# A change to a kernel

A Trainium2 kernel in raw Bass. Each change is traced through the code before it is run; then its result is given, and at the end why.

## The inputs

From the reference program:

~~~python
D_MODEL = 1024
BATCH = 1
SEQ = 512
DEPTH = 1
DEC_BATCH = 8
DEC_SEQ = 8
PAST_LEN = 4096
PAGE_SIZE = 128
D_LRU = D_MODEL // 2
D_RET = D_MODEL - D_LRU
N_LRU_BLOCKS = 8
LRU_BLOCK = D_LRU // N_LRU_BLOCKS
CONV_W = 4
LRU_C = 8.0
N_RET_HEADS = 4
RET_DK = D_RET // N_RET_HEADS
RET_DV = D_RET // N_RET_HEADS
D_QK = N_RET_HEADS * RET_DK
RET_CHUNK = 128
ROPE_BASE = 10000.0
D_IN_PROJ = 2 * D_LRU + 2 * D_QK + 2 * D_RET
SPLITS = (D_LRU, 2 * D_LRU, 2 * D_LRU + D_QK, 2 * D_LRU + 2 * D_QK, 2 * D_LRU + 2 * D_QK + D_RET)
N_EXPERT_GROUPS = 4
EXPERTS_PER_GROUP = 4
N_EXPERTS = N_EXPERT_GROUPS * EXPERTS_PER_GROUP
TOP_K_IN_GROUP = 2
D_EXPERT = 256
NORM_EPS = 1e-6
GN_EPS = 1e-5
kernel_name = 'hymba_rglru_retention_hmoe_step'
F32 = jnp.float32
~~~

The reference program's inputs, by name, type and shape:

~~~text
x_prompt: float32 [1, 512, 1024]
x_sample: float32 [8, 8, 1024]
state_conv: float32 [1, 8, 3, 512]
state_lru: float32 [1, 8, 512]
state_ret: float32 [1, 8, 4, 128, 128]
c_prompt: float32 [1, 1024]
c_sample: float32 [8, 1024]
w_mod: float32 [1, 1024, 6144]
b_mod: float32 [1, 6144]
norm_pre_mix: float32 [1, 1024]
norm_post_mix: float32 [1, 1024]
norm_pre_ffn: float32 [1, 1024]
norm_post_ffn: float32 [1, 1024]
w_in: float32 [1, 1024, 3072]
conv_w: float32 [1, 4, 512]
conv_b: float32 [1, 512]
w_rgate: float32 [1, 8, 64, 64]
b_rgate: float32 [1, 8, 64]
w_igate: float32 [1, 8, 64, 64]
b_igate: float32 [1, 8, 64]
lru_lambda: float32 [1, 512]
ret_gn_w: float32 [1, 512]
w_out: float32 [1, 1024, 1024]
w_router_group: float32 [1, 1024, 4]
b_router_group: float32 [1, 4]
w_router_expert: float32 [1, 1024, 16]
b_router_expert: float32 [1, 16]
w_exp_gate: float32 [1, 16, 1024, 256]
w_exp_up: float32 [1, 16, 1024, 256]
w_exp_down: float32 [1, 16, 256, 1024]
~~~

## The kernel

This version passes the check below. Parts that the changes do not touch are left out, as marked.

~~~python
import math
from contextlib import ExitStack
import numpy as np
import concourse.bass as bass
from concourse import mybir
ALU = mybir.AluOpType
ACT = mybir.ActivationFunctionType
AX = mybir.AxisListType
F32 = mybir.dt.float32
F16 = mybir.dt.float16
I32 = mybir.dt.int32
U32 = mybir.dt.uint32
P = 128
D = 1024
SEQ = 512
DB, DT = 8, 8
NS = DB * DT
NTOK = SEQ + NS
KT = D // P
DL = 512
MT = DL // P
CONVW = 4
NH = 4
DK = 128
PAST = 4096
NE = 16
# ... lines 27 to 29 left out
FT = FE // P
NORM_EPS = 1e-6
GN_EPS = 1e-5
# ... lines 33 to 39 stand in the diff
SLOT = 2048
LOG_G = [math.log1p(-(2.0 ** (-5.0 - h))) for h in range(NH)]
GAMMA_CHUNK = [math.exp(P * g) for g in LOG_G]
GAMMA_STEP = [math.exp(DT * g) for g in LOG_G]
C_ID = 0
C_MP = C_ID + P
C_MS = C_MP + P
C_COS = C_MS + NS
C_SIN = C_COS + TILES * 64
C_DQ = C_SIN + TILES * 64
C_DK = C_DQ + 2 * NH
C_BM = C_DK + 2 * NH
C_REV = C_BM + DB
C_TRI = C_REV + NG
C_IOTA = C_TRI + P
# ... lines 55 to 61 stand in the diff
    c = np.zeros((P, NCONST), np.float32)
    i = np.arange(P)
    c[:, C_ID:C_ID + P] = np.eye(P)
    c[:, C_MP:C_MP + P] = i[:, None] <= i[None, :]
    s = np.arange(NS)
    same = (s[:, None] // DT) == (s[None, :] // DT)
    c[:NS, C_MS:C_MS + NS] = same & (s[:, None] <= s[None, :])
    half = DK // 2
    inv = np.float32(10000.0) ** (-np.arange(half, dtype=np.float32) / np.float32(half))
    for t in range(TILES):
        pos = (t * P + i if t < TILES - 1 else PAST + i % DT).astype(np.float32)
# ... lines 73 to 75 left out
    for h in range(NH):
        c[:, C_DQ + h] = np.exp((i + 1) * LOG_G[h]) * DK ** -0.5
        c[:, C_DQ + NH + h] = np.exp((i % DT + 1) * LOG_G[h]) * DK ** -0.5
        c[:, C_DK + h] = np.exp(-(i + 1) * LOG_G[h])
        c[:, C_DK + NH + h] = np.exp(-(i % DT + 1) * LOG_G[h])
    for b in range(DB):
        c[b * DT:(b + 1) * DT, C_BM + b] = 1.0
    c[:, C_REV:C_REV + NG] = NG - np.arange(NG)
    c[:, C_TRI:C_TRI + P] = i[:, None] < i[None, :]
    c[:, C_IOTA:C_IOTA + P] = 1 + i
    for t in range(TILES):
# ... lines 87 to 97 stand in the diff
        out += [("wg", e, 0), ("wu", e, 0), ("wd", e, 0)]
# ... lines 99 to 108 stand in the diff
def place_pieces():
    held = [(-1 + s * 0.01, None) for s in range(SLOTS)]
    uses = [0] * SLOTS
    slot, before, nth = {}, {}, {}
# ... lines 113 to 119 left out
def build(nc, x_prompt, x_sample, state_conv, state_lru, state_ret, c_prompt, c_sample, w_mod, b_mod,
# ... lines 121 to 125 left out
    slot, before, nth = place_pieces()
    with ExitStack() as ctx:
        def sb(name, shape, dt=F32):
            return ctx.enter_context(nc.sbuf_tensor(name, shape, dt))
        def sem(name):
            return ctx.enter_context(nc.semaphore(name))
        mod_rows_dram = nc.dram_tensor("mod_rows_dram", (1 + DB, 6 * D), F32, kind="Internal").ap()
        u2_dram = nc.dram_tensor("u2_dram", (NTOK, D), F32, kind="Internal").ap()
        slots_dram = nc.dram_tensor("slots_dram", (NE * P, D), F32, kind="Internal").ap()
        bank = [ctx.enter_context(nc.psum_tensor(f"bank{i}", [P, 512], F32)) for i in range(8)]
        x = sb("x", [P, TILES, D])
        uT = sb("uT", [P, KT, NTOK])
# ... lines 138 to 146 stand in the diff
        brt = sb("brt", [P, NG + NE])
        ss = sb("ss", [P, 4, TILES, 2])
        softp = sb("softp", [P, 8, MT])
        gst = sb("gst", [P, NH, 6])
        gmv = sb("gmv", [P, NH, 2])
        grs = sb("grs", [P, NH])
        tails = sb("tails", [P, MT, 36])
        logit = sb("logit", [P, TILES, NG + NE])
        gates = sb("gates", [P, TILES, NE])
        tri = sb("tri", [P, P], F16)
        ones = sb("ones", [P, P], F16)
# ... lines 158 to 160 left out
        slot_tok = sb("slot_tok", [P, NE], U32)
        tok_slot = sb("tok_slot", [P, 2, TILES], U32)
        tailrow = sb("tailrow", [36, DL])
        rtb = sb("rtb", [P, 168])
        eps = sb("eps", [P, 2])
        arena = sb("arena", [P, 14336])
        def region(at, *dims):
            v = arena[:, at:at + int(np.prod(dims))]
            if len(dims) == 2:
                v = v.rearrange("p (a b) -> p a b", b=dims[1])
# ... lines 171 to 186 stand in the diff
        s0 = [region(0, DB, DK), region(1024, DB, DK)]
        vblk = region(2048, DB, DK)
        tab = {n: region(8192 + i * D, D)
               for i, n in enumerate(("g1p", "g1s", "a2p", "a2s", "s2p", "s2s"))}
        tab["g2p"], tab["g2s"] = tab["a2p"], tab["a2s"]
        t1 = region(3072, D)
        u2 = [region(4096, D), region(5120, D)]
        junk = region(6144, D)
        Y = region(0, TILES, D)
        hb = [region(5120 + i * FE, FE) for i in range(2)]
# ... lines 197 to 209 left out
        oh = [region(13200 + i * TILES * NE, TILES, NE) for i in range(2)]
        rank, rank1, place = (region(13200 + i * TILES * NE, TILES, NE) for i in range(2, 5))
        count1 = region(13600, 1)
        gcol = region(13640, TILES, 1)
        slotf = region(13616, TILES)
        ident = con[:, C_ID:C_ID + P]
        cosv = con[:, C_COS:C_COS + TILES * 64].rearrange("p (t d) -> p t d", d=64)
        sinv = con[:, C_SIN:C_SIN + TILES * 64].rearrange("p (t d) -> p t d", d=64)
# ... lines 218 to 227 stand in the diff
        s_misc = sem("s_misc")
        landed = [sem(f"landed{i}") for i in range(SLOTS)]
# ... lines 230 to 232 left out
        s_setupT = sem("s_setupT")
        s_rowsT = sem("s_rowsT")
# ... lines 235 to 242 stand in the diff
        s_xre = sem("s_xre")
        s_yge = sem("s_yge")
# ... lines 245 to 253 left out
        s_lru = sem("s_lru")
        s_h = sem("s_h")
        s_hy = sem("s_hy")
# ... lines 257 to 346 left out
        s_act = sem("s_act")
        s_pool = sem("s_pool")
# ... lines 349 to 356 stand in the diff
                used[p] = (s_out, TILES)
            elif kind in ("wg", "wu"):
                used[p] = (s_in, a + 1)
            else:
                used[p] = (s_down, a + 1)
# ... lines 362 to 365 left out
        def weights(eng, piece):
            eng.wait_ge(landed[slot[piece]], 16 * nth[piece])
            return ring[:, slot[piece], :]
        def spread(eng, parts, done):
            for name, k in parts:
                eng.dma_start(tab[name + "p"], mod_rows_dram[0:1, k * D:(k + 1) * D]
                              .to_broadcast([P, D])).then_inc(done, 16)
                for b in range(DB):
                    eng.dma_start(tab[name + "s"][b * DT:(b + 1) * DT, :],
                                  mod_rows_dram[1 + b:2 + b, k * D:(k + 1) * D]
                                  .to_broadcast([DT, D])).then_inc(done, 16)
# ... lines 377 to 381 left out
        def _(sp):
            def load(p):
                kind, a, b = p
# ... lines 385 to 391 stand in the diff
                    src = w[0, b * 4 * P:(b + 1) * 4 * P, a * 512:(a + 1) * 512].rearrange(
                        "(k p) n -> p k n", p=P)
                    dst = dst.rearrange("p (k n) -> p k n", n=512)
                elif kind == "wd":
                    src = w_exp_down[0, a].rearrange("(k p) n -> p k n", p=P)
                    dst = dst.rearrange("p (k n) -> p k n", n=D)
                else:
                    w = w_exp_gate if kind == "wg" else w_exp_up
# ... lines 400 to 417 stand in the diff
            with sp.If(overflow(sp)):
                for p in early:
                    sp.wait_ge(landed[slot[p]], 16 * nth[p])
                with sp.Fori(0, NE) as e:
                    sp.wait_ge(s_y, e * TILES + 1)
                    for j, (w, n) in enumerate(((w_exp_gate, FE), (w_exp_up, FE), (w_exp_down, D))):
                        sp.dma_start(ring[:, j, :].rearrange("p (k n) -> p k n", n=n),
                                     w[0, bass.ds(e, 1)].rearrange("a (k p) n -> p (a k) n", p=P))\
                            .then_inc(s_fw, 16)
            with sp.Else():
                for p in late:
# ... lines 429 to 458 stand in the diff
            pool.dma_start(wrt[:, :, NG:], w_router_expert[0].rearrange("(k p) n -> p k n", p=P))\
                .then_inc(s_misc, 16)
# ... lines 461 to 470 stand in the diff
            spread(pool, (("g1", 2), ("s2", 3), ("a2", 4)), s_tab)
            pool.wait_ge(s_tail, 1)
# ... lines 473 to 537 left out
        def _(pe):
            def mm(out, lhsT, rhs, first, last):
# ... lines 540 to 603 stand in the diff
                    for a in range(2):
                        q = slice(64 * a, 64 * a + 64)
                        mm(bank[5 + gi][q, :], wgate[q, gi, m, :], xc[m % 2][q, 0:SEQ], True, True)
                    for a in range(2):
                        q = slice(64 * a, 64 * a + 64)
# ... lines 609 to 638 stand in the diff
                last = turn(bank[7][0:36, m * P:(m + 1) * P], tails[:, m, :])
            last.then_inc(s_tailT, 1)
            def project(t, c):
                w = [weights(pe, ("in", 2 + c, h)).rearrange("p (k n) -> p k n", n=512)
# ... lines 643 to 649 stand in the diff
                    last = mm(bank[c][0:n, :], uT[:, k, t * P:t * P + n], w[k // 4][:, k % 4, :],
                              k == 0, k == KT - 1)
                last.then_inc(s_proj, 1)
            def turn_qk(t):
# ... lines 654 to 660 stand in the diff
                    pe.wait_ge(s_st, t)
                for b, src in ((4, qr), (5, kr[t % 2])):
                    for h in range(NH):
                        last = turn(bank[b][:, h * P:h * P + n], src[0:n, h * P:(h + 1) * P])
# ... lines 665 to 698 left out
            def sample_outputs():
# ... lines 700 to 703 left out
                for h in range(NH):
# ... lines 705 to 708 left out
                    for b in range(DB):
                        q0 = h * P + b * DT
# ... lines 711 to 739 left out
            def out_proj(t):
# ... lines 741 to 746 left out
                for c in range(2):
                    for k in range(KT):
                        w = weights(pe, ("out", c, k // 4)).rearrange("p (k n) -> p k n", n=512)
                        src = hy[:, k] if k < MT else outbT[:, k - MT]
# ... lines 751 to 880 left out
                expert_out(NE - 1)
        @block.scalar
# ... lines 883 to 911 stand in the diff
                smp = b[:, 3 + SEQ:].rearrange("p (b t) -> p b t", t=3 + DT)
# ... lines 913 to 919 stand in the diff
                  ACT.Copy, s_act)
                f(smp[:, :, 0:3], stT[:, m, 0:24].rearrange("p (b t) -> p b t", t=3),
                  ACT.Copy, s_xre)
            def sigmoids(m):
                act.wait_ge(s_gate, m + 1)
                if m >= 1:
                    act.wait_ge(s_lru, m)
                for gi, buf in ((0, R), (1, I)):
                    f(buf[:, 0:SEQ], bank[5 + gi][:], ACT.Sigmoid, s_act,
                      bias=parT[:, m, 5 + gi:6 + gi])
                    f(buf[:, SEQ:], bank[7][:, gi * NS:(gi + 1) * NS], ACT.Sigmoid, s_sig,
                      bias=parT[:, m, 5 + gi:6 + gi])
                act.wait_ge(s_sig, 2 * m + 2)
                if m == 0:
                    act.wait_ge(s_spout, 1)
                f(R, R, ACT.Tanh, s_tanh, scale=softp[:, 7, m:m + 1])
# ... lines 936 to 961 stand in the diff
                n = rows(t)
                kind = NH * (t == TILES - 1)
                act.wait_ge(s_proj, 4 * t + c + 1)
                if c < 2:
                    dst, col = ((qs, C_DQ), (ks, C_DK))[c]
                    act.wait_ge(s_rot, 2 * t - 1 + c) if t else None
                    for h in range(NH):
                        f(dst[0:n, h * P:(h + 1) * P], bank[c][0:n, h * P:(h + 1) * P], ACT.Copy,
                          s_act if h < NH - 1 else s_pe,
                          scale=con[0:n, col + kind + h:col + kind + h + 1])
# ... lines 972 to 1011 left out
            def square_m(t):
# ... lines 1013 to 1018 left out
                f(ss[0:n, 1, t, 1:2], ss[0:n, 1, t, 1:2], ACT.Identity, s_msum, scale=1.0 / D,
                  bias=eps[0:n, 0:1])
                act.wait_ge(s_msum, t + 1)
                f(ss[0:n, 1, t, 0:1], ss[0:n, 1, t, 0:1], ACT.Sqrt, s_mrms, scale=1.0 / D,
                  bias=ss[0:n, 1, t, 1:2])
            def square_x(t):
# ... lines 1025 to 1028 left out
                f(ss[0:n, 2, t, 0:1], ss[0:n, 2, t, 0:1], ACT.Sqrt, s_x1rms, scale=1.0 / D,
                  bias=eps[0:n, 0:1])
# ... lines 1031 to 1099 left out
            def store_y(t):
                act.wait_ge(s_fin, t + 1)
                dst = (y_prompt[0, t * P:(t + 1) * P, :] if t < TILES - 1
                       else y_sample.rearrange("b t d -> (b t) d"))
                act.dma_start(dst, x[0:rows(t), t, :]).then_inc(s_yout, 16)
            for t in range(TILES):
# ... lines 1106 to 1111 left out
                f(ss[0:n, 3, t, 0:1], ss[0:n, 3, t, 0:1], ACT.Sqrt, s_frms, scale=1.0 / D,
                  bias=eps[0:n, 0:1])
# ... lines 1114 to 1118 left out
        def _(dve):
            v = nc.vector
            count = [0]
            def link(ins):
# ... lines 1123 to 1131 stand in the diff
            dve.wait_ge(s_xrms, 1)
            link(v.reciprocal(ss[:, 0, :, 0], ss[:, 0, :, 0]))
            for t in range(TILES):
# ... lines 1135 to 1140 stand in the diff
            link(v.tensor_scalar(softp[:, 4], softp[:, 2], -1.0, None, ALU.add))
            link(v.tensor_scalar(softp[:, 5], softp[:, 4], 0.0, None, ALU.is_equal))
            link(v.tensor_tensor(out=softp[:, 4], in0=softp[:, 4], in1=softp[:, 5], op=ALU.add))
            link(v.reciprocal(softp[:, 4], softp[:, 4]))
            dve.wait_ge(s_spln, 1)
            link(v.tensor_tensor(out=softp[:, 3], in0=softp[:, 3], in1=softp[:, 5], op=ALU.add))
            link(v.tensor_tensor(out=softp[:, 3], in0=softp[:, 3], in1=softp[:, 4], op=ALU.mult))
            link(v.tensor_tensor(out=softp[:, 3], in0=softp[:, 3], in1=softp[:, 1], op=ALU.mult))
# ... lines 1149 to 1190 stand in the diff
                v.tensor_copy(tails[:, m, 3:27].rearrange("p (b t) -> p b t", t=3), smp[:, :, DT:])\
                    .then_inc(s_tl, 1)
                v.tensor_scalar(o[:, 0:SEQ], b[:, 0:SEQ], parT[:, m, 0:1], parT[:, m, 4:5],
                                ALU.mult, ALU.add)
                link(v.tensor_scalar(osm, smp[:, :, 0:DT], parT[:, m, 0:1], parT[:, m, 4:5],
                                     ALU.mult, ALU.add))
                for j in range(1, CONVW):
                    v.scalar_tensor_tensor(out=o[:, 0:SEQ], in0=b[:, j:j + SEQ],
                                           scalar=parT[:, m, j:j + 1], in1=o[:, 0:SEQ],
                                           op0=ALU.mult, op1=ALU.add)
# ... lines 1201 to 1203 left out
                    link(last) if j < CONVW - 1 else last.then_inc(s_conv, 1)
            def rg_lru(m):
# ... lines 1206 to 1218 left out
                I0 = I[:, SEQ:].rearrange("p (b t) -> p b t", t=DT)[:, :, 0]
                link(v.tensor_tensor(out=Q[:, 0:DB], in0=A0, in1=stT[:, m, 24:32], op=ALU.mult))
                link(v.tensor_tensor(out=I0, in0=I0, in1=Q[:, 0:DB], op=ALU.add))
                link(v.tensor_scalar(A0, A0, 0.0, None, ALU.mult))
                v.tensor_tensor_scan(hy[:, m], A, I, 0.0, ALU.mult, ALU.add).then_inc(s_lru, 1)
                dve.wait_ge(s_lru, m + 1)
                v.tensor_copy(tails[:, m, 27:28], hy[:, m, SEQ - 1:SEQ]).then_inc(s_tl, 1)
                v.tensor_copy(tails[:, m, 28:36],
                              hy[:, m, SEQ:].rearrange("p (b t) -> p b t", t=DT)[:, :, DT - 1])\
                    .then_inc(s_h, 1)
# ... lines 1229 to 1235 stand in the diff
            rg_lru(0)
# ... lines 1237 to 1249 stand in the diff
                halves = lambda r: r[0:n].rearrange("p (h z d) -> p h z d", z=2, d=64)
                cs = cosv[0:n, t][:, None, :].to_broadcast([n, 2 * NH, 64])
                sn = sinv[0:n, t][:, None, :].to_broadcast([n, NH, 64])
# ... lines 1253 to 1268 left out
                v.tensor_tensor(out=halves(dst)[:, :, 1], in0=halves(dst)[:, :, 1],
                                in1=halves(tB)[:, :, 1], op=ALU.add).then_inc(s_rot, 1)
# ... lines 1271 to 1280 left out
            def advance(t):
                dve.wait_ge(s_kv, t + 1)
                dve.wait_ge(s_o, t + 1)
                if t == 0:
                    src = bank[5]
                else:
                    link(v.tensor_tensor(out=tS, in0=S, in1=bank[5][:], op=ALU.add))
                    src = tS
# ... lines 1289 to 1320 left out
            def sample_states():
                for h in range(NH):
                    dve.wait_ge(s_cross, h + 1)
                    for n in range(2):
                        part = s0[h % 2][:, 4 * n:4 * n + 4, :].rearrange("p b e -> p (b e)")
# ... lines 1326 to 1345 left out
            def after_mixer(t):
# ... lines 1347 to 1369 left out
                v.tensor_tensor(out=u2[t % 2][0:n], in0=u2[t % 2][0:n],
                                in1=tab["s2" + tag(t)][0:n], op=ALU.add).then_inc(s_u2, 1)
            def take_logits(t):
                n = rows(t)
                dve.wait_ge(s_rtr, t + 1)
                v.tensor_tensor(out=logit[0:n, t], in0=bank[6][0:n, 0:NG + NE], in1=brt[0:n],
                                op=ALU.add).then_inc(s_lg, 1)
            v.tensor_copy(tri[:], con[:, C_TRI:C_TRI + P]).then_inc(s_half, 1)
            v.memset(ones[:], 1.0).then_inc(s_half, 1)
            v.tensor_copy(tok[:], con[:, C_TOK:C_TOK + TILES]).then_inc(s_half, 1)
            v.memset(logit[:], 0.0).then_inc(s_tl, 1)
            dve.wait_ge(s_tl, 3 * MT + 1)
# ... lines 1382 to 1417 left out
            v.tensor_tensor(out=sel[:], in0=oh[0], in1=oh[1], op=ALU.add).then_inc(s_rsel, 1)
# ... lines 1419 to 1430 left out
            with dve.If(overflow(dve)):
# ... lines 1432 to 1436 left out
                v.tensor_tensor(out=gates[:], in0=oh[0], in1=oh[1], op=ALU.add).then_inc(s_fb, 1)
# ... lines 1438 to 1461 left out
            with dve.Else():
# ... lines 1463 to 1472 left out
                v.tensor_tensor(out=place, in0=ranks, in1=con[:, None, C_BASE:C_BASE + NE]
                                .to_broadcast([P, TILES, NE]), op=ALU.add).then_inc(s_hit0, 1)
# ... lines 1475 to 1521 left out
                for t in range(TILES):
# ... lines 1523 to 1526 left out
                    v.scalar_tensor_tensor(out=Y[0:n, t], in0=og[t % 2][1][0:n],
                                           scalar=rm2[0:n, t:t + 1], in1=Y[0:n, t], op0=ALU.mult,
                                           op1=ALU.add).then_inc(s_f, 1)
# ... lines 1530 to 1563 left out
~~~

## The check

Each version is built for the chip and then run in the instruction-level simulator with its race detector on. The run must end, and the outputs must be finite and agree with the reference within bounds. A version can fail by a data race, a semaphore race, a deadlock, NaN or inf, wrong values, a read of memory that it has not written, or a refusal by the build. The simulator fills memory that was never written with NaN and refuses most reads of bytes that still belong to an earlier tile. The race detector takes semaphore waits and drains, with what follows from them, as order. Queue order serves between TensorE's matmuls and transposes, except in the row-tile case below; on another engine it does not order a compute instruction's write after an earlier compute instruction's read, whatever the distance. It also counts as data races, when nothing orders them, two engines on one PSUM bank and 32-partition quadrant, reads included; two matmuls from different row tiles of one tiling mode into one bank and quadrant; and two Pool instructions in which different Q7 cores both read or both write the same 16 partitions, the cores being counted from each operand's start partition. A wait on an engine's compute instruction covers its earlier compute instructions. Most reads of SBUF or PSUM bytes last written under another tensor's name are refused, padding included.

## Change 1, to the kernel above

~~~diff
--- before.py
+++ after.py
@@ -33,7 +33,7 @@
 TILES = SEQ // P + 1
 SROWS = NS
 XRW = 3 + SEQ + DB * (3 + DT)
-NMOD = 3
+NMOD = 2
 SLOTS = 9
 CAPACITY = P
 AHEAD = 3
@@ -55,7 +55,8 @@
 C_TOK = C_IOTA + P
 C_VALID = C_TOK + TILES
 C_BASE = C_VALID + TILES
-NCONST = C_BASE + NE
+C_SUM = C_BASE + NE
+NCONST = C_SUM + 32
 def rows(t):
     return P if t < TILES - 1 else SROWS
 def shape_constants():
@@ -87,11 +88,12 @@
         c[:, C_TOK + t] = t * P + i
         c[:, C_VALID + t] = i < rows(t)
     c[:, C_BASE:C_BASE + NE] = P * np.arange(NE)
+    c[:, C_SUM:C_SUM + 32] = i[:, None] % 32 == np.arange(32)[None, :]
     return c
 def weight_pieces():
-    out = [("mod", 0, k) for k in range(KT)]
-    out += [("in", 0, 0), ("in", 0, 1)] + [("mod", 1, k) for k in range(KT)]
-    out += [("in", 1, 0), ("in", 1, 1)] + [("mod", 2, k) for k in range(KT)]
+    out = [("scale", 0, i) for i in range(4)] + [("in", 0, 0)]
+    out += [("scale", 1, i) for i in range(4)] + [("in", 0, 1)]
+    out += [("in", 1, 0), ("in", 1, 1)] + [("mod", g, k) for g in (1, 2) for k in range(KT)]
     out += [("in", c, h) for c in range(2, 6) for h in range(2)]
     out += [("out", n, h) for n in range(2) for h in range(2)]
     for e in range(NE):
@@ -99,10 +101,12 @@
     return out
 def used_up(piece):
     kind, a, b = piece
+    if kind == "scale":
+        return 4 * a + b
     if kind == "mod":
-        return {0: 0, 1: 10, 2: 30}[a] + b
+        return 1 + 10 * a + b
     if kind == "in":
-        return {0: 15.5, 1: 35.5}.get(a, 50 + a)
+        return {0: 10, 1: 29.5}.get(a, 50 + a)
     if kind == "out":
         return 60
     return 70 + a + (1.5 if kind == "wd" else 0)
@@ -138,9 +142,9 @@
         ring = sb("ring", [P, SLOTS, SLOT])
         hy = sb("hy", [P, MT, NTOK])
         outbT = sb("outbT", [P, NH, NTOK])
-        rowsT = sb("rowsT", [P, 416])
+        rowsT = sb("rowsT", [P, 440])
         con = sb("con", [P, NCONST])
-        modT = sb("modT", [P, 4, 4, 32])
+        scaleT = sb("scaleT", [P, 2, KT, 16])
         wgate = sb("wgate", [P, 2, MT, 64])
         gnw = sb("gnw", [P, DL])
         wrt = sb("wrt", [P, KT, NG + NE])
@@ -171,16 +175,16 @@
             return v
         xn = region(0, TILES, D)
         bm = region(5120, NMOD, 512)
-        nm = region(6656, NMOD, 512)
+        nm = region(6144, NMOD, 512)
+        part = region(7168, 2, 512)
         crow = hy[0:32, 0:2, :].rearrange("p a b -> p (a b)")[:, 0:D]
+        brow = hy[0:24, 0:2, :].rearrange("p a b -> p (a b)")[:, D:D + P]
         par = hy[0:8, 2, 0:DL]
         srow = hy[0:32, 3, 0:DL]
         xr = [region(8192 + i * XRW, XRW) for i in range(2)]
         xc = [region(9408 + i * NTOK, NTOK) for i in range(2)]
-        ge = [region(10560 + i * NTOK, NTOK) for i in range(2)]
-        R, I, Q = (region(11712 + i * NTOK, NTOK) for i in range(3))
-        A = region(13440, NTOK)
-        Z = ge[1]
+        ge = [region(i * NTOK, NTOK) for i in range(MT)]
+        R, I, Q, A, Z = (region(10560 + i * NTOK, NTOK) for i in range(5))
         qs, ks, tB, tS, kr1, vv1, gg1, kr0, vv0, gg0, qr, S, qT, kT, sm, ob = (
             region(i * 512, 512) for i in range(16))
         kr, vv, gg = [kr0, kr1], [vv0, vv1], [gg0, gg1]
@@ -218,10 +222,13 @@
         cT = rowsT[:, 0:256].rearrange("p (k r) -> p k r", r=32)
         parT = rowsT[:, 256:288].rearrange("p (m r) -> p m r", r=8)
         stT = rowsT[:, 288:416].rearrange("p (m r) -> p m r", r=32)
+        biasT = rowsT[:, 416:440].rearrange("p (j k) -> p j k", k=KT)
         s_c = sem("s_c")
         s_zero = sem("s_zero")
-        s_x = sem("s_x")
+        s_xt = [sem(f"s_xt{t}") for t in range(TILES)]
+        s_id = sem("s_id")
         s_con = sem("s_con")
+        s_clear = sem("s_clear")
         s_par = sem("s_par")
         s_bm = sem("s_bm")
         s_wg = sem("s_wg")
@@ -235,8 +242,13 @@
         s_uTp = sem("s_uTp")
         s_mod = sem("s_mod")
         s_modrow = sem("s_modrow")
-        s_modTp = sem("s_modTp")
-        s_modT = sem("s_modT")
+        s_scale = sem("s_scale")
+        s_parta = sem("s_parta")
+        s_partd = sem("s_partd")
+        s_scaleT = sem("s_scaleT")
+        s_scaled = sem("s_scaled")
+        s_rawa = sem("s_rawa")
+        s_rawd = sem("s_rawd")
         s_uTa = sem("s_uTa")
         s_uTd = sem("s_uTd")
         s_xr = sem("s_xr")
@@ -349,8 +361,10 @@
         used = {}
         for p in weight_pieces():
             kind, a, b = p
-            if kind == "mod":
-                used[p] = (s_mod, KT * a + b + 1)
+            if kind == "scale":
+                used[p] = (s_scale, 4 * a + b + 1)
+            elif kind == "mod":
+                used[p] = (s_mod, KT * (a - 1) + b + 1)
             elif kind == "in":
                 used[p] = (s_xr, MT * (a + 1)) if a < 2 else (s_proj, 4 * (TILES - 1) + a - 1)
             elif kind == "out":
@@ -385,7 +399,12 @@
                 if before[p] is not None:
                     sp.wait_ge(*used[before[p]])
                 dst = ring[:, slot[p], :]
-                if kind == "mod":
+                if kind == "scale":
+                    c0 = (1 - b // 2) * D + a * 512
+                    src = w_mod[0, (b % 2) * 4 * P:(b % 2 + 1) * 4 * P, c0:c0 + 512].rearrange(
+                        "(k p) n -> p k n", p=P)
+                    dst = dst.rearrange("p (k n) -> p k n", n=512)
+                elif kind == "mod":
                     src = w_mod[0, b * P:(b + 1) * P, a * 2048:(a + 1) * 2048]
                 elif kind in ("in", "out"):
                     w = w_in if kind == "in" else w_out
@@ -400,18 +419,6 @@
                     src = w[0, a].rearrange("(k p) n -> p k n", p=P)
                     dst = dst.rearrange("p (k n) -> p k n", n=FE)
                 sp.dma_start(dst, src).then_inc(landed[slot[p]], 16)
-            sp.wait_ge(s_zero, 1)
-            sp.dma_start(crow[0:1, :], c_prompt).then_inc(s_c, 16)
-            sp.dma_start(crow[1:1 + DB, :], c_sample).then_inc(s_c, 16)
-            for r in range(CONVW):
-                sp.dma_start(par[r:r + 1, :], conv_w[0, r:r + 1, :]).then_inc(s_par, 16)
-            sp.dma_start(par[4:5, :], conv_b).then_inc(s_par, 16)
-            sp.dma_start(par[5:6, :], b_rgate.rearrange("a n k -> a (n k)")).then_inc(s_par, 16)
-            sp.dma_start(par[6:7, :], b_igate.rearrange("a n k -> a (n k)")).then_inc(s_par, 16)
-            sp.dma_start(par[7:8, :], lru_lambda).then_inc(s_par, 16)
-            sp.dma_start(srow[0:24, :], state_conv.rearrange("a b w c -> (a b w) c"))\
-                .then_inc(s_par, 16)
-            sp.dma_start(srow[24:32, :], state_lru[0]).then_inc(s_par, 16)
             for p in weight_pieces():
                 if p not in late:
                     load(p)
@@ -429,30 +436,35 @@
                     load(p)
         @block.gpsimd
         def _(pool):
-            pool.memset(hy[0:32, 0:2, :], 0.0).then_inc(s_zero, 1)
-            pool.memset(ss[:], 1.0).then_inc(s_zero, 1)
-            pool.memset(eps[:, 0:1], NORM_EPS).then_inc(s_zero, 1)
-            pool.memset(eps[:, 1:2], GN_EPS).then_inc(s_zero, 1)
-            for i in range(2):
-                pool.memset(xr[i][:, 0:3], 0.0).then_inc(s_zero, 1)
-            pool.wait_ge(s_zero, 6)
-            pool.memset(nm[0:64, 0, :], 1.0).then_inc(s_zero, 1)
-            pool.wait_ge(s_zero, 7)
-            pool.memset(nm[64:128, 1, :], 1.0).then_inc(s_zero, 1)
-            for j in range(4):
-                pool.dma_start(bm[32 * j:32 * j + 32, :, :],
-                               b_mod.rearrange("a (g j n) -> a g j n", g=NMOD, j=4)[:, :, j, :]
-                               .to_broadcast([32, NMOD, 512])).then_inc(s_bm, 16)
-            for gq, j0, w in ((0, 2, norm_pre_mix), (1, 0, norm_post_mix), (2, 0, norm_pre_ffn),
-                              (2, 2, norm_post_ffn)):
-                for j in range(2):
-                    q0 = 32 * (j0 + j)
-                    pool.dma_start(nm[q0:q0 + 32, gq, :], w[0:1, j * 512:(j + 1) * 512]
-                                   .to_broadcast([32, 512])).then_inc(s_bm, 16)
+            for r in range(CONVW):
+                pool.dma_start(par[r:r + 1, :], conv_w[0, r:r + 1, :]).then_inc(s_par, 16)
+            pool.dma_start(par[4:5, :], conv_b).then_inc(s_par, 16)
+            pool.dma_start(par[5:6, :], b_rgate.rearrange("a n k -> a (n k)")).then_inc(s_par, 16)
+            pool.dma_start(par[6:7, :], b_igate.rearrange("a n k -> a (n k)")).then_inc(s_par, 16)
+            pool.dma_start(par[7:8, :], lru_lambda).then_inc(s_par, 16)
+            pool.dma_start(srow[0:24, :], state_conv.rearrange("a b w c -> (a b w) c"))\
+                .then_inc(s_par, 16)
+            pool.dma_start(srow[24:32, :], state_lru[0]).then_inc(s_par, 16)
+            pool.dma_start(brow[0:16, :], b_mod[0, 0:2 * D].rearrange("(r n) -> r n", n=P))\
+                .then_inc(s_par, 16)
+            pool.dma_start(brow[16:24, :], norm_pre_mix[0].rearrange("(r n) -> r n", n=P))\
+                .then_inc(s_par, 16)
+            pool.wait_ge(s_scale, 4)
             for gi, w in enumerate((w_rgate, w_igate)):
                 wv = w[0].rearrange("(m a) j k -> a j m k", a=2)
                 for a in range(2):
                     pool.dma_start(wgate[64 * a:64 * a + 64, gi, :, :], wv[a]).then_inc(s_wg, 16)
+            pool.wait_ge(s_scale, 8)
+            pool.wait_ge(s_clear, 3)
+            for j in range(4):
+                pool.dma_start(bm[32 * j:32 * j + 32, :, :],
+                               b_mod.rearrange("a (g j n) -> a g j n", g=NMOD + 1, j=4)[:, 1:, j, :]
+                               .to_broadcast([32, NMOD, 512])).then_inc(s_bm, 16)
+            for gq, j0, w in ((1, 0, norm_post_mix), (2, 0, norm_pre_ffn), (2, 2, norm_post_ffn)):
+                for j in range(2):
+                    q0 = 32 * (j0 + j)
+                    pool.dma_start(nm[q0:q0 + 32, gq - 1, :], w[0:1, j * 512:(j + 1) * 512]
+                                   .to_broadcast([32, 512])).then_inc(s_bm, 16)
             pool.dma_start(gnw[:], ret_gn_w.to_broadcast([P, DL])).then_inc(s_misc, 16)
             pool.dma_start(wrt[:, :, 0:NG], w_router_group[0].rearrange("(k p) n -> p k n", p=P))\
                 .then_inc(s_misc, 16)
@@ -461,10 +473,10 @@
             pool.dma_start(brt[:, 0:NG], b_router_group.to_broadcast([P, NG])).then_inc(s_misc, 16)
             pool.dma_start(brt[:, NG:], b_router_expert.to_broadcast([P, NE])).then_inc(s_misc, 16)
             for gq in (1, 2):
-                pool.wait_ge(s_modrow, gq + 1)
+                pool.wait_ge(s_modrow, gq)
                 for j in range(4):
                     c0 = gq * 2048 + j * 512
-                    pool.dma_start(mod_rows_dram[:, c0:c0 + 512], bm[32 * j:32 * j + 1 + DB, gq, :])\
+                    pool.dma_start(mod_rows_dram[:, c0:c0 + 512], bm[32 * j:32 * j + 1 + DB, gq - 1, :])\
                         .then_inc(s_modst, 16)
             pool.wait_ge(s_modst, 16 * 8)
             pool.wait_ge(s_hy, MT)
@@ -540,64 +552,96 @@
                 return nc.tensor.matmul(out, lhsT, rhs, start=first, stop=last)
             def turn(out, src):
                 return nc.tensor.transpose(out, src, ident[0:src.shape[0], 0:src.shape[0]])
-            pe.wait_ge(s_con, 16)
+            pe.wait_ge(s_id, 16)
             pe.wait_ge(s_silu, 1)
-            pe.wait_ge(s_par, 16 * 10)
             for k in range(KT):
                 turn(bank[0][:, 32 * k:32 * k + 32], crow[:, k * P:(k + 1) * P])
+            pe.wait_ge(s_par, 16 * 12)
             for m in range(MT):
                 turn(bank[0][:, 256 + 8 * m:264 + 8 * m], par[:, m * P:(m + 1) * P])
             for m in range(MT):
-                last = turn(bank[0][:, 288 + 32 * m:320 + 32 * m], srow[:, m * P:(m + 1) * P])
-            last.then_inc(s_setupT, 1)
-            def turn_x(k, b):
+                turn(bank[0][:, 288 + 32 * m:320 + 32 * m], srow[:, m * P:(m + 1) * P])
+            turn(bank[0][:, 416:440], brow).then_inc(s_setupT, 1)
+            def turn_x(k):
                 for t in range(TILES - 1):
-                    last = turn(bank[b][:, t * P:(t + 1) * P], xn[:, t, k * P:(k + 1) * P])
+                    last = turn(bank[2 + k % 6][:, t * P:(t + 1) * P], xn[:, t, k * P:(k + 1) * P])
                 last.then_inc(s_uTp, 1)
             pe.wait_ge(s_xn, TILES)
-            for k in range(7):
-                turn_x(k, k + 1)
-            def mod_step(gq, k, b):
+            for k in range(6):
+                turn_x(k)
+            pe.wait_ge(s_rawa, 1)
+            turn_x(6)
+            pe.wait_ge(s_rawd, 1)
+            turn_x(7)
+            pe.wait_ge(s_rawa, 2)
+            for k in range(KT):
+                last = turn(bank[4][:, k * NS:(k + 1) * NS], xn[0:NS, TILES - 1, k * P:(k + 1) * P])
+            last.then_inc(s_uTp, 1)
+            def scale_part(h, i):
+                w = weights(pe, ("scale", h, i)).rearrange("p (k n) -> p k n", n=512)
+                if h == 0 and i == 0:
+                    pe.wait_ge(s_rowsT, 1)
+                if h == 1 and i == 0:
+                    pe.wait_ge(s_scaled, 1)
+                for g in range(4):
+                    last = mm(bank[i // 2][32 * g:32 * g + 32, :], cT[:, 4 * (i % 2) + g, :],
+                              w[:, g, :], i % 2 == 0, i % 2 == 1)
+                last.then_inc(s_scale, 1)
+            def scale_sum(h):
+                pe.wait_ge(s_con, 16)
+                for j, done in ((0, s_parta), (1, s_partd)):
+                    pe.wait_ge(done, h + 1)
+                    for k in range(4):
+                        last = mm(bank[j][:, 32 * k:32 * k + 32], part[:, j, k * P:(k + 1) * P],
+                                  con[:, C_SUM:C_SUM + 32], True, True)
+                last.then_inc(s_scaleT, 1)
+            half = NTOK // 2
+            def input_mm(c, m, h, b, n):
+                w = weights(pe, ("in", c, h)).rearrange("p (k n) -> p k n", n=512)
+                for k in range(4 * h, 4 * h + 4):
+                    last = mm(bank[b + n][:, 0:half], w[:, k % 4, m * P:(m + 1) * P],
+                              uT[:, k, n * half:(n + 1) * half], k == 0, k == KT - 1)
+                return last
+            def by_channel(c, m):
+                b = 0 if m % 2 != c else 2
+                if (c, m) == (1, 0):
+                    pe.wait_ge(s_xre, 1)
+                elif (c, m) == (1, 1):
+                    pe.wait_ge(s_xre, 4)
+                elif c:
+                    pe.wait_ge(s_yge, m - 1)
+                else:
+                    pe.wait_ge(s_scaled, 2)
+                for n in range(2):
+                    for h in range(2):
+                        last = input_mm(c, m, h, b, n)
+                last.then_inc(s_xr, 1)
+            for h in range(2):
+                for i in range(4):
+                    scale_part(h, i)
+                scale_sum(h)
+                pe.wait_ge(s_uTa, 2 * (h + 1))
+                pe.wait_ge(s_uTd, 3 * (h + 1))
+                for m in range(3):
+                    for n in range(2):
+                        last = input_mm(0, m, h, 2 + 2 * m, n)
+                    if h == 1:
+                        last.then_inc(s_xr, 1)
+            def mod_step(gq, k):
                 w = weights(pe, ("mod", gq, k))
+                if gq == 1 and k == 0:
+                    pe.wait_ge(s_xre, 2)
+                if gq == 2 and k == 0:
+                    pe.wait_ge(s_modrow, 1)
                 for j in range(4):
-                    last = mm(bank[b][32 * j:32 * j + 32, :], cT[:, k, :],
+                    last = mm(bank[4][32 * j:32 * j + 32, :], cT[:, k, :],
                               w[:, j * 512:(j + 1) * 512], k == 0, k == KT - 1)
                 last.then_inc(s_mod, 1)
-            pe.wait_ge(s_rowsT, 1)
-            for k in range(KT):
-                mod_step(0, k, 0)
-            pe.wait_ge(s_modrow, 1)
-            for q in range(4):
-                last = turn(bank[0][:, q * P:(q + 1) * P], bm[:, 0, q * P:(q + 1) * P])
-            last.then_inc(s_modTp, 1)
-            pe.wait_ge(s_uTa, 1)
-            turn_x(7, 1)
-            pe.wait_ge(s_uTd, 1)
-            for k in range(KT):
-                last = nc.tensor.transpose(bank[2][:, k * NS:(k + 1) * NS],
-                                           xn[0:NS, TILES - 1, k * P:(k + 1) * P], ident[0:NS, 0:NS])
-            last.then_inc(s_uTp, 1)
-            half = NTOK // 2
-            def by_channel(c, m):
-                i = MT * c + m
-                w = [weights(pe, ("in", c, h)).rearrange("p (k n) -> p k n", n=512) for h in range(2)]
-                if i == 0:
-                    pe.wait_ge(s_uTa, 4)
-                    pe.wait_ge(s_uTd, 5)
-                if i >= 2:
-                    if i - 2 < MT:
-                        pe.wait_ge(s_xre, i - 1)
-                    else:
-                        pe.wait_ge(s_yge, i - 1 - MT)
-                for n in range(2):
-                    for k in range(KT):
-                        last = mm(bank[2 * (i % 2) + n][:, 0:half],
-                                  w[k // 4][:, k % 4, m * P:(m + 1) * P],
-                                  uT[:, k, n * half:(n + 1) * half], k == 0, k == KT - 1)
-                last.then_inc(s_xr, 1)
             def gate_products(m):
                 pe.wait_ge(s_conv, m + 1)
                 pe.wait_ge(s_wg, 16 * 4)
+                if m == 0:
+                    pe.wait_ge(s_xre, 3)
                 if m >= 1:
                     pe.wait_ge(s_sig, 2 * m)
                 for gi in range(2):
@@ -609,30 +653,25 @@
                         last = mm(bank[7][q, gi * NS:(gi + 1) * NS], wgate[q, gi, m, :],
                                   xc[m % 2][q, SEQ:NTOK], True, True)
                 last.then_inc(s_gate, 1)
-            by_channel(0, 0)
-            mod_step(1, 0, 4)
-            mod_step(1, 1, 4)
-            by_channel(0, 1)
-            mod_step(1, 2, 4)
-            mod_step(1, 3, 4)
+            by_channel(0, 3)
+            mod_step(1, 0)
+            mod_step(1, 1)
+            by_channel(1, 0)
             gate_products(0)
-            by_channel(0, 2)
-            mod_step(1, 4, 4)
-            mod_step(1, 5, 4)
+            for k in range(2, 6):
+                mod_step(1, k)
+            by_channel(1, 1)
             gate_products(1)
-            by_channel(0, 3)
-            mod_step(1, 6, 4)
-            mod_step(1, 7, 4)
+            mod_step(1, 6)
+            mod_step(1, 7)
+            by_channel(1, 2)
             gate_products(2)
-            by_channel(1, 0)
-            pe.wait_ge(s_modrow, 2)
-            mod_step(2, 0, 4)
-            mod_step(2, 1, 4)
+            for k in range(4):
+                mod_step(2, k)
+            by_channel(1, 3)
             gate_products(3)
-            for m in range(1, MT):
-                by_channel(1, m)
-                mod_step(2, 2 * m, 4)
-                mod_step(2, 2 * m + 1, 4)
+            for k in range(4, KT):
+                mod_step(2, k)
             pe.wait_ge(s_h, MT)
             pe.wait_ge(s_sig, 2 * MT)
             for m in range(MT):
@@ -643,7 +682,7 @@
                      for h in range(2)]
                 n = rows(t)
                 if t == 0:
-                    pe.wait_ge(s_yge, 3 + (c >= 2))
+                    pe.wait_ge(s_yge, 4 - (c >= 2))
                 else:
                     pe.wait_ge(s_pe, 4 * (t - 1) + c + 1)
                 for k in range(KT):
@@ -654,7 +693,7 @@
                 n = rows(t)
                 pe.wait_ge(s_rot, 2 * t + 2)
                 if t == 0:
-                    pe.wait_ge(s_modrow, 3)
+                    pe.wait_ge(s_modrow, 2)
                     pe.wait_ge(s_sig, 2 * MT)
                 else:
                     pe.wait_ge(s_obTe, t)
@@ -883,29 +922,44 @@
         def _(act):
             def f(out, src, func, done, **kw):
                 return nc.scalar.activation(out, src, func, **kw).then_inc(done, 1)
-            act.dma_start(x[:, 0:TILES - 1, :], x_prompt[0].rearrange("(t p) d -> p t d", p=P))\
-                .then_inc(s_x, 16)
+            act.dma_start(con[:, C_ID:C_ID + P], consts[:, C_ID:C_ID + P]).then_inc(s_id, 16)
+            act.wait_ge(s_zero, 1)
+            act.dma_start(crow[0:1, :], c_prompt).then_inc(s_c, 16)
+            act.dma_start(crow[1:1 + DB, :], c_sample).then_inc(s_c, 16)
+            for t in range(TILES - 1):
+                act.dma_start(x[:, t, :], x_prompt[0, t * P:(t + 1) * P, :]).then_inc(s_xt[t], 16)
             act.dma_start(x[0:NS, TILES - 1, :], x_sample.rearrange("b t d -> (b t) d"))\
-                .then_inc(s_x, 16)
-            act.dma_start(con[:], consts).then_inc(s_con, 16)
+                .then_inc(s_xt[TILES - 1], 16)
+            act.dma_start(con[:, C_ID + P:], consts[:, C_ID + P:]).then_inc(s_con, 16)
             act.wait_ge(s_c, 32)
             f(crow, crow, ACT.Silu, s_silu)
             act.wait_ge(s_zero, 4)
-            act.wait_ge(s_x, 32)
             for t in range(TILES):
                 n = rows(t)
+                act.wait_ge(s_xt[t], 16)
                 f(xn[0:n, t], x[0:n, t], ACT.Square, s_sq, accum_out=ss[0:n, 0, t, 0:1])
             act.wait_ge(s_sq, TILES)
             f(ss[:, 0, :, 0], ss[:, 0, :, 0], ACT.Sqrt, s_xrms, scale=1.0 / D, bias=eps[:, 0:1])
+            for k in range(0, KT, 2):
+                act.wait_ge(s_uTp, k + 1)
+                f(uT[:, k, 0:SEQ], bank[2 + k % 6][:], ACT.Copy, s_rawa)
+            def scale_u(h):
+                act.wait_ge(s_scale, 4 * h + 2)
+                if h:
+                    act.wait_ge(s_scaleT, h)
+                f(part[:, 0], bank[0][:], ACT.Copy, s_parta)
+                act.wait_ge(s_scaled, h + 1)
+                if h == 0:
+                    act.wait_ge(s_rawa, 4)
+                for k in (4 * h, 4 * h + 2):
+                    f(uT[:, k, 0:SEQ], uT[:, k, 0:SEQ], ACT.Identity, s_uTa,
+                      scale=scaleT[:, 0, k, 0:1], bias=scaleT[:, 1, k, 0:1])
+            scale_u(0)
             act.wait_ge(s_spin, 1)
             f(softp[:, 1], softp[:, 0], ACT.Exp, s_spexp, scale=-1.0)
             act.wait_ge(s_spin, 2)
             f(softp[:, 3], softp[:, 2], ACT.Ln, s_spln)
-            act.wait_ge(s_modT, 1)
-            act.wait_ge(s_uTp, 7)
-            for k in range(0, KT, 2):
-                f(uT[:, k, 0:SEQ], bank[k % 7 + 1][:], ACT.Identity, s_uTa,
-                  scale=modT[:, k % 4, 2 + k // 4, 0:1], bias=modT[:, k % 4, k // 4, 0:1])
+            scale_u(1)
             half = NTOK // 2
             def take_xr(m):
                 b = xr[m % 2]
@@ -913,7 +967,7 @@
                 act.wait_ge(s_xr, m + 1)
                 if m >= 2:
                     act.wait_ge(s_conv, m - 1)
-                b0, b1 = bank[2 * (m % 2)], bank[2 * (m % 2) + 1]
+                b0, b1 = bank[(2 + 2 * m) % 8], bank[(2 + 2 * m) % 8 + 1]
                 f(b[:, 3:3 + half], b0[:, 0:half], ACT.Copy, s_act)
                 f(b[:, 3 + half:3 + SEQ], b1[:, 0:SEQ - half], ACT.Copy, s_act)
                 f(smp[:, :, 3:], b1[:, SEQ - half:half].rearrange("p (b t) -> p b t", t=DT),
@@ -936,26 +990,22 @@
                 act.wait_ge(s_tanh, m + 1)
                 f(Z, R, ACT.Sqrt, s_root, scale=-1.0)
             def gelus(m):
-                i = MT + m
-                act.wait_ge(s_xr, i + 1)
-                if m >= 1:
-                    act.wait_ge(s_lru, MT)
-                if m >= 2:
-                    act.wait_ge(s_hy, m - 1)
+                act.wait_ge(s_xr, MT + m + 1)
                 for n in range(2):
-                    f(ge[m % 2][:, n * half:(n + 1) * half], bank[2 * (i % 2) + n][:, 0:half],
+                    f(ge[m][:, n * half:(n + 1) * half], bank[2 - 2 * (m % 2) + n][:, 0:half],
                       ACT.Gelu_apprx_tanh, s_act if n == 0 else s_yge)
             take_xr(0)
             take_xr(1)
+            take_xr(2)
             sigmoids(0)
-            take_xr(2)
+            take_xr(3)
+            gelus(0)
             sigmoids(1)
-            take_xr(3)
+            gelus(1)
             sigmoids(2)
-            gelus(0)
+            gelus(2)
             sigmoids(3)
-            for m in range(1, MT):
-                gelus(m)
+            gelus(3)
             act.wait_ge(s_tailT, 1)
             f(tailrow[:], bank[7][0:36, :], ACT.Copy, s_tail)
             def take(t, c):
@@ -1123,9 +1173,17 @@
                 count[0] += 1
                 ins.then_inc(s_vec, 1)
                 dve.wait_ge(s_vec, count[0])
+            v.memset(crow, 0.0).then_inc(s_zero, 1)
+            v.memset(ss[:], 1.0).then_inc(s_zero, 1)
+            v.memset(eps[:, 0:1], NORM_EPS).then_inc(s_zero, 1)
+            v.memset(eps[:, 1:2], GN_EPS).then_inc(s_zero, 1)
+            v.memset(nm[64:128, 0, :], 1.0).then_inc(s_clear, 1)
+            for i in range(2):
+                v.memset(xr[i][:, 0:3], 0.0).then_inc(s_clear, 1)
             dve.wait_ge(s_setupT, 1)
-            v.tensor_copy(rowsT[:], bank[0][:, 0:416]).then_inc(s_rowsT, 1)
+            v.tensor_copy(rowsT[:], bank[0][:, 0:440]).then_inc(s_rowsT, 1)
             dve.wait_ge(s_rowsT, 1)
+            link(v.tensor_scalar(biasT[:, 1], biasT[:, 1], 1.0, None, ALU.add))
             lam = parT[:, :, 7]
             v.scalar_tensor_tensor(out=softp[:, 0], in0=lam, scalar=-1.0, in1=lam, op0=ALU.mult,
                                    op1=ALU.max).then_inc(s_spin, 1)
@@ -1135,6 +1193,35 @@
                 n = rows(t)
                 v.tensor_scalar(xn[0:n, t], x[0:n, t], ss[0:n, 0, t, 0:1], None, ALU.mult)\
                     .then_inc(s_xn, 1)
+            for k in range(1, KT, 2):
+                dve.wait_ge(s_uTp, k + 1)
+                v.tensor_copy(uT[:, k, 0:SEQ], bank[2 + k % 6][:]).then_inc(s_rawd, 1)
+            dve.wait_ge(s_uTp, 9)
+            v.tensor_copy(uT[:, :, SEQ:NTOK], bank[4][:].rearrange("p (k i) -> p k i", i=NS))\
+                .then_inc(s_rawd, 1)
+            def scale_u(h):
+                q = slice(4 * h, 4 * h + 4)
+                dve.wait_ge(s_scale, 4 * h + 4)
+                v.tensor_copy(part[:, 1], bank[1][:]).then_inc(s_partd, 1)
+                dve.wait_ge(s_scaleT, h + 1)
+                of = lambda j: bank[j][:, 0:P].rearrange("p (k r) -> p k r", r=32)[:, :, 0:1 + DB]
+                wide = lambda r: r.unsqueeze(2).to_broadcast([P, 4, 1 + DB])
+                a, b = scaleT[:, 0, q, 0:1 + DB], scaleT[:, 1, q, 0:1 + DB]
+                v.tensor_tensor(out=b, in0=of(1), in1=wide(biasT[:, 0, q]), op=ALU.add)
+                link(v.tensor_tensor(out=a, in0=of(0), in1=wide(biasT[:, 1, q]), op=ALU.add))
+                v.tensor_tensor(out=a, in0=a, in1=wide(biasT[:, 2, q]), op=ALU.mult)\
+                    .then_inc(s_scaled, 1)
+                dve.wait_ge(s_scaled, h + 1)
+                if h == 0:
+                    dve.wait_ge(s_rawd, 5)
+                for k in (4 * h + 1, 4 * h + 3):
+                    v.tensor_scalar(uT[:, k, 0:SEQ], uT[:, k, 0:SEQ], scaleT[:, 0, k, 0:1],
+                                    scaleT[:, 1, k, 0:1], ALU.mult, ALU.add).then_inc(s_uTd, 1)
+                each = lambda j: scaleT[:, j, q, 1:1 + DB].unsqueeze(3).to_broadcast([P, 4, DB, DT])
+                u = uT[:, q, SEQ:NTOK].rearrange("p k (b t) -> p k b t", t=DT)
+                link(v.tensor_tensor(out=u, in0=u, in1=each(0), op=ALU.mult))
+                v.tensor_tensor(out=u, in0=u, in1=each(1), op=ALU.add).then_inc(s_uTd, 1)
+            scale_u(0)
             dve.wait_ge(s_spexp, 1)
             v.tensor_scalar(softp[:, 2], softp[:, 1], 1.0, None, ALU.add).then_inc(s_spin, 1)
             dve.wait_ge(s_spin, 2)
@@ -1149,42 +1236,24 @@
             link(v.tensor_scalar(softp[:, 6], lam, -1.0, 0.0, ALU.mult, ALU.max))
             link(v.tensor_tensor(out=softp[:, 6], in0=softp[:, 6], in1=softp[:, 3], op=ALU.add))
             v.tensor_scalar(softp[:, 7], softp[:, 6], -4.0, None, ALU.mult).then_inc(s_spout, 1)
-            def mod_rows(gq, b):
-                if gq == 0:
-                    dve.wait_ge(s_bm, 16 * 12)
-                    dve.wait_ge(s_zero, 8)
-                    link(v.tensor_scalar(bm[64:128, 0, :], bm[64:128, 0, :], 1.0, None, ALU.add))
-                    link(v.tensor_scalar(bm[0:64, 2, :], bm[0:64, 2, :], 1.0, None, ALU.add))
-                dve.wait_ge(s_mod, KT * (gq + 1))
-                link(v.tensor_tensor(out=bm[:, gq], in0=bank[b][:], in1=bm[:, gq], op=ALU.add))
-                v.tensor_tensor(out=bm[:, gq], in0=bm[:, gq], in1=nm[:, gq], op=ALU.mult)\
+            scale_u(1)
+            def mod_rows(gq):
+                if gq == 1:
+                    dve.wait_ge(s_bm, 16 * 10)
+                    dve.wait_ge(s_clear, 3)
+                    link(v.tensor_scalar(bm[0:64, 1, :], bm[0:64, 1, :], 1.0, None, ALU.add))
+                dve.wait_ge(s_mod, KT * gq)
+                i = gq - 1
+                link(v.tensor_tensor(out=bm[:, i], in0=bank[4][:], in1=bm[:, i], op=ALU.add))
+                v.tensor_tensor(out=bm[:, i], in0=bm[:, i], in1=nm[:, i], op=ALU.mult)\
                     .then_inc(s_modrow, 1)
-            mod_rows(0, 0)
-            dve.wait_ge(s_modTp, 1)
-            v.tensor_copy(modT[:].rearrange("p a b c -> p (a b c)"), bank[0][:]).then_inc(s_modT, 1)
-            dve.wait_ge(s_modT, 1)
-            for k in range(1, KT, 2):
-                if k == 7:
-                    dve.wait_ge(s_uTp, 8)
-                v.tensor_scalar(uT[:, k, 0:SEQ], bank[k % 7 + 1][:],
-                                modT[:, k % 4, 2 + k // 4, 0:1], modT[:, k % 4, k // 4, 0:1],
-                                ALU.mult, ALU.add).then_inc(s_uTd, 1)
-            dve.wait_ge(s_uTp, 9)
-            for j in range(2):
-                u = uT[:, 4 * j:4 * j + 4, SEQ:NTOK]
-                for q in range(4):
-                    row = lambda jj: modT[:, q, jj, 1:1 + DB].unsqueeze(2).to_broadcast([P, DB, DT])
-                    uq = u[:, q].rearrange("p (b t) -> p b t", t=DT)
-                    link(v.tensor_tensor(
-                        out=uq, in0=bank[2][:, (4 * j + q) * NS:(4 * j + q + 1) * NS].rearrange(
-                            "p (b t) -> p b t", t=DT), in1=row(2 + j), op=ALU.mult))
-                    last = v.tensor_tensor(out=uq, in0=uq, in1=row(j), op=ALU.add)
-                    link(last) if (j, q) != (1, 3) else last.then_inc(s_uTd, 1)
             def conv(m):
                 b, o = xr[m % 2], xc[m % 2]
                 smp = b[:, 3 + SEQ:].rearrange("p (b t) -> p b t", t=3 + DT)
                 osm = o[:, SEQ:].rearrange("p (b t) -> p b t", t=DT)
                 dve.wait_ge(s_xre, m + 1)
+                if m == 0:
+                    dve.wait_ge(s_clear, 3)
                 if m >= 2:
                     dve.wait_ge(s_lru, m - 1)
                 v.tensor_copy(tails[:, m, 0:3], b[:, SEQ:SEQ + 3]).then_inc(s_tl, 1)
@@ -1229,7 +1298,7 @@
             def gated(m):
                 dve.wait_ge(s_yge, m + 1)
                 dve.wait_ge(s_h, m + 1)
-                v.tensor_tensor(out=hy[:, m], in0=hy[:, m], in1=ge[m % 2], op=ALU.mult)\
+                v.tensor_tensor(out=hy[:, m], in0=hy[:, m], in1=ge[m], op=ALU.mult)\
                     .then_inc(s_hy, 1)
             conv(0)
             conv(1)
@@ -1237,13 +1306,13 @@
             conv(2)
             rg_lru(1)
             conv(3)
-            mod_rows(1, 4)
+            mod_rows(1)
             rg_lru(2)
             gated(0)
             rg_lru(3)
             for m in range(1, MT):
                 gated(m)
-            mod_rows(2, 4)
+            mod_rows(2)
             def rotate(t, c):
                 n = rows(t)
                 src, dst = ((qs, qr), (ks, kr[t % 2]))[c]
~~~

### Trace

1. The hunks in order.
- `NMOD` goes 3→2. `C_SUM` adds 32 columns holding `i % 32 == r`.
- "scale" pieces replace the "mod" group 0 pieces, and `used_up` follows.
- `rowsT` grows to 440, and `scaleT` replaces `modT`.
- Arena: `nm` at 6144, `part` at 7168, four `ge` at `i * NTOK`, and R, I, Q, A, Z from 10560.
- Semaphores: `s_x` is split into `s_xt`. `s_id`, `s_clear`, `s_scale`, `s_parta`, `s_partd`, `s_scaleT`, `s_scaled`, `s_rawa` and `s_rawd` are new.
- SP loads scale pieces. Parameter loads move to Pool, and c loads go to the scalar queue.
- PE gets `scale_part`, `scale_sum`, a split `input_mm`, a new bank choice in `by_channel`, and a new interleave.
- ScalarE and VectorE get raw copies and in-place scaling. `take_xr` and `gelus` use other banks. `mod_rows` drops group 0.

2. Setup. Is `brow` disjoint from the cleared `crow`? The flattened `hy[0:24, 0:2, :]` has 1152 columns. `crow` is 0..1023 and `brow` 1024..1151, so Pool's unguarded load touches other bytes. Twelve loads raise `s_par`, matching `pe.wait_ge(s_par, 16 * 12)`. `crow` loads follow `act.wait_ge(s_zero, 1)`, the first VectorE memset. These setup accesses are ordered.

3. Scale arithmetic. `c0 = (1 - b // 2) * D + a * 512`: i=0,1 take scale columns into bank 0, and i=2,3 take shift columns into bank 1. Quadrant g sums k=g (first, start True) and k=4+g (start False). `first_mm` clears one bank × quadrant, as the Trainium skill's PSUM page states, so the four column tiles do not disturb one another. `C_SUM` then sums the four quadrants. `biasT[:, 1]` gets its +1, and `a` is multiplied by `biasT[:, 2]`. The values are right.

4. Banks 0 and 1 through that phase. `scale_sum` waits `s_parta` and `s_partd` at h+1 before overwriting. `scale_part(1, 0)` waits `s_scaled` 1, which covers VectorE's reads of both banks. ScalarE rewrites `part[:, 0]` only after `s_scaleT` 1. All accesses are ordered.

5. The x turns. k=0..5 use banks 2..7. k=6 reuses bank 2 after `s_rawa` 1, k=7 bank 3 after `s_rawd` 1, and samples bank 4 after `s_rawa` 2. For h=0, `input_mm` waits `s_uTa` 2 and `s_uTd` 3, and these follow all raw copies (`s_rawa` 4, `s_rawd` 5). Banks 2 to 7 are free by then, and m=0,1,2 take pairs 2/3, 4/5, 6/7.

6. `by_channel` against its readers. The line is `b = 0 if m % 2 != c else 2`.
- (0,3): 1 != 0, so b=0. `take_xr(3)` reads `bank[(2 + 6) % 8]`, banks 0 and 1. This agrees.
- (1,0): 0 != 1 is true, so b=0. `gelus(0)` reads `bank[2 - 0 + n]`, banks 2 and 3. This disagrees.
- (1,1): 1 != 1 is false, so b=2. `gelus(1)` reads banks 0 and 1. This disagrees.
- (1,2): b=0, while `gelus(2)` reads 2/3. (1,3): b=2, while `gelus(3)` reads 0/1.
The waits also belong to the opposite choice: (1,0) waits `s_xre` 1, which frees banks 2/3, and (1,1) waits `s_xre` 4, which frees 0/1.

7. Does (1,0) race with `take_xr(3)` on banks 0/1? ScalarE's order is `take_xr(2)`, `sigmoids(0)`, `take_xr(3)`. `sigmoids(0)` waits `s_gate` 1, raised by `gate_products(0)`, which PE issues after `by_channel(1, 0)`. The read therefore comes after the overwrite: it is ordered, but channel block 3 gets gate projections in place of its own. This is a wrong value, not a race.

8. Does (1,1) race with `gelus(0)` on banks 2/3? PE waits `s_xre` 4, raised by the last activation of `take_xr(3)`, then writes banks 2 and 3. ScalarE goes straight from `take_xr(3)` to `gelus(0)`, which waits `s_xr` MT+0+1 = 5. (1,0) already raised that, before `s_gate` 1. So `gelus(0)` reads banks 2/3 with no wait for (1,1), whose increment makes 6, and (1,1) does not wait for `s_yge` 1. Each side starts after `s_xre` 4's producer and neither waits for the other. PE's mod steps 2..5 were issued before (1,1), but they give no order toward ScalarE. PE write and ScalarE read share bank and quadrant unordered, which the PSUM page names as a collision.

9. The next trip repeats it. (1,2) waits `s_yge` 1 and writes banks 0/1. `gelus(1)` reads 0/1 after `s_xr` 6, which (1,1) raises, and no wait orders the two.

10. Remaining places. `ge[1]` is 576..1151 and overlaps `ks` at 512..1023. `take(0, 1)` has no rotation wait at t=0. `s_tailT` gives `s_h` 4, which covers `gated(0)` but not `gated(1)`, issued after `rg_lru(3)`. No printed wait orders that read before the `ks` write, a second likely race; the lines between are partly left out. `bm[:, 0]`, stored by Pool's DMA, now lies under `qr` at 5120; the start of `rotate` is left out, so that stays open.

11. `mod_rows` counts: 4 + 6 loads give `16 * 10`, and `s_mod` 8 and 16 match `KT * gq`. `mod_step(1, 0)` takes bank 4 after `s_xre` 2, and `mod_step(2, 0)` waits `s_modrow` 1. These agree.

12. Weighing. No cycle shows: (1,1)'s `s_xre` 4 needs `s_gate` 1, which PE issues earlier. The bank choice makes values wrong, but the run does not stop on that. The unordered PE write and ScalarE read of banks 2 and 3 exist on every schedule and are met while it runs, ahead of the output comparison. The `ge`/`ks` overlap points the same way. The forecast is a data race, a PSUM conflict between `by_channel(1, 1)` and `gelus(0)`.

Verdict before the run: it fails with a data race (chance of passing: 2 in 100).

### Result

The version failed with a data race.

~~~text
PsumBankConflict: PSUM bank conflict (core 0): PE WRITE(bank2) and the earlier Activation READ(bank2) both use PSUM bank 2, partitions 0-31, and nothing orders them: the earlier instruction is Activation instruction #51 and engine PE is only synchronized with Activation instructions through #50.
Prior Instruction I-2758 : ACT Activation wait:S[s_xr]>=5 out=[dt.float32@arena_set:[[14336, 128], [1, 288]]] in=[dt.float32@bank2_set:[[512, 128], [1, 288]], 0, 1, 0] func=ActivationFunctionType.Gelu_apprx_tanh  update:S[s_act]++1
Current Instruction I-794 :  PE Matmult wait:S[landed1]>=32 out=[dt.float32@bank2_set:[[512, 128], [1, 288]]] in=[dt.float32@uT_set:[[4608, 128], [1, 288]], dt.float32@ring_set+2176:[[18432, 128], [1, 128]]] start_tensor_calc=True stop_tensor_calc=False tile_size=(128, 128) tile_position=(0, 0) 
~~~

## Trying a fix

Steps 6 and 8 found it: `bank2` is written by `by_channel(1, 1)` (I-794) and read by `gelus(0)` (I-2758, `S[s_xr]>=5`, Activation #51; PE knows #50). The parity test is mended. Step 10's `ge`/`ks` overlap and likely `bm`/`qr` overlap get waits.

~~~diff
--- before.py
+++ after.py
@@ -604,5 +604,5 @@
                 return last
             def by_channel(c, m):
-                b = 0 if m % 2 != c else 2
+                b = 0 if m % 2 else 2
                 if (c, m) == (1, 0):
                     pe.wait_ge(s_xre, 1)
@@ -1009,4 +1009,5 @@
             act.wait_ge(s_tailT, 1)
             f(tailrow[:], bank[7][0:36, :], ACT.Copy, s_tail)
+            act.wait_ge(s_hy, MT)
             def take(t, c):
                 n = rows(t)
@@ -1314,4 +1315,5 @@
                 gated(m)
             mod_rows(2)
+            dve.wait_ge(s_modst, 16 * 8)
             def rotate(t, c):
                 n = rows(t)
~~~

Blocks (0,3), (1,1) and (1,3) now use banks 0/1, and (1,0) and (1,2) use 2/3, matching the readers and the printed waits. `s_hy` 4 depends only on work ahead of it; `s_modst` 128 needs `s_modrow` 2, raised before the new VectorE wait, so neither closes a cycle. A hidden overlap in left-out lines remains the main risk. A pass is likely. Chance of passing: 82 in 100.

The patched version passed the check.

The run confirms the bank choice, not either added wait by itself; the patched version was not run on a chip. The parity line cures the fault. `act.wait_ge(s_hy, MT)` and `dve.wait_ge(s_modst, 16 * 8)` may order more than is needed: both guess that left-out lines hold no such order. Where those lines hold no such order, the waits keep ScalarE's later work behind the `gated` calls and VectorE's behind Pool's stores. For the `ge`/`ks` overlap `s_hy` 2 would be enough: `ks` ends at 1023 and `ge[2]` begins at 1152.

## Why change 1 failed

The rule is that two engines may not use one PSUM bank and quadrant without an order between them; it comes from the check and from the Trainium skill's PSUM page. Before the change, writer and readers both took `2 * (i % 2) + n`, and the waits on `s_xre` and `s_yge` freed that same pair.

A chip is harmed (not run): `gelus(0)` does not get the projection that (1, 0) wrote, and `take_xr(3)` reads overwritten banks whatever the timing. A real overlap raises `PSUM_COLLISION`, says the PSUM page.

The trace in hindsight. The forecast was right. Steps 6 and 8 decided it: the bank table, then the missing order between `gelus(0)` and `by_channel(1, 1)`. Recounted, steps 7, 9 and 11 hold. The wrong read of step 7 comes before the stop, since `take_xr(3)` precedes `gelus(0)` on ScalarE, but the outputs were never compared. The second pair of step 9, `by_channel(1, 2)` with `gelus(1)`, was not reached. The patched version has neither fault.

Step 10's overlap of 576..1151 with 512..1023 is real, but "a second likely race" rested on left-out lines, among them the calls of `take`. The message names no such race, and the patched version adds waits at this overlap and at `bm[:, 0]` under `qr`, so its pass does not show that either one raced. Step 10 is wrong that the start of `rotate` is left out: its first lines, through `sn`, are printed, and the lines after them are left out. Step 12's "points the same way" added nothing firm; the verdict stands without it.

To carry over. When a change re-deals PSUM banks among calls, tabulate writer bank, reader bank and the wait that frees the bank for every call; a parity rule that also depends on the group can swap writer and reader while the waits still describe the intended order.
